# A change to a kernel

A Trainium2 kernel in Tile. Each change is traced through the code before it is run; then its result is given, and at the end why.

## The inputs

From the reference program:

~~~python
D_MODEL = 1024
BATCH = 1
SEQ = 512
DEPTH = 1
DEC_BATCH = 1
DEC_SEQ = 32
PAST_LEN = 1024
CHUNK = 64
D_HEAD = 64
H_A = 6
H_B = 6
H_M = 4
D_A = H_A * D_HEAD
D_B = H_B * D_HEAD
D_M = H_M * D_HEAD
D_MIX = D_A + D_B + D_M
A_LEFT_CHUNKS = 8
A_WINDOW = A_LEFT_CHUNKS * CHUNK
REL_CLIP = 256
H_IDX = 8
D_IDX = 32
TOPK_MAX = 256
N_MEM = 256
Q_BLOCK = 128
ROPE_THETA = 10000.0
EPS = 1e-6
ATTN_SCALE = D_HEAD ** -0.5
COL_SIZES = (D_A, D_A, D_A, D_A, D_B, D_B, D_B, D_B, D_M, D_M, H_IDX * D_IDX, D_IDX, H_IDX)
IN_COLS = sum(COL_SIZES)
kernel_name = 'hymba_chunk_band_dsa_memory_step'
_drawn_inputs = setup_inputs
def setup_inputs(seed: int = 0) -> dict:
    key = jax.random.key(seed)
    ks = jax.random.split(key, 18)
    nrm = lambda k, shape, scale=1.0: jax.random.normal(k, shape, jnp.float32) * scale
    a_rows = min(A_WINDOW, PAST_LEN)
    return {
        'x_prompt': nrm(ks[0], (BATCH, SEQ, D_MODEL)),
        'x_sample': nrm(ks[1], (DEC_BATCH, DEC_SEQ, D_MODEL)),
        'mem_prompt': nrm(ks[2], (BATCH, N_MEM, D_MODEL)),
        'cache_a_k': nrm(ks[3], (DEPTH, DEC_BATCH, a_rows, H_A, D_HEAD)),
        'cache_a_v': nrm(ks[4], (DEPTH, DEC_BATCH, a_rows, H_A, D_HEAD)),
        'cache_b_k': nrm(ks[5], (DEPTH, DEC_BATCH, PAST_LEN, H_B, D_HEAD)),
        'cache_b_v': nrm(ks[6], (DEPTH, DEC_BATCH, PAST_LEN, H_B, D_HEAD)),
        'cache_b_kidx': nrm(ks[7], (DEPTH, DEC_BATCH, PAST_LEN, D_IDX)),
        'cache_mem_k': nrm(ks[8], (DEPTH, DEC_BATCH, N_MEM, H_M, D_HEAD)),
        'cache_mem_v': nrm(ks[9], (DEPTH, DEC_BATCH, N_MEM, H_M, D_HEAD)),
        'norm_mix_g': 1.0 + nrm(ks[10], (DEPTH, D_MODEL), 0.02),
        'w_in': nrm(ks[11], (DEPTH, D_MODEL, IN_COLS), D_MODEL ** -0.5),
        'rel_bias_a': nrm(ks[12], (DEPTH, H_A, 2 * REL_CLIP + 1), 0.1),
        'norm_mem_g': 1.0 + nrm(ks[13], (DEPTH, D_MODEL), 0.02),
        'w_mem_kv': nrm(ks[14], (DEPTH, D_MODEL, 2 * D_M), D_MODEL ** -0.5),
        'w_out': nrm(ks[15], (DEPTH, D_MIX, D_MODEL), D_MIX ** -0.5),
        'norm_final_g': 1.0 + nrm(ks[16], (D_MODEL,), 0.02),
    }
def setup_inputs(seed=0):
    import zlib
    import numpy as np
    out = dict(_drawn_inputs(seed))
    spreads = {}
    factors = {'cache_a_k': 2.917,
     'norm_mix_g': 2.881,
     'rel_bias_a': 8.0,
     'norm_mem_g': 2.729,
     'norm_final_g': 2.857}
    for name, (base, spread) in spreads.items():
        noise = np.random.default_rng([zlib.crc32(name.encode()), seed]).standard_normal(out[name].shape)
        drawn = base * np.exp(spread * noise) if base else spread * noise
        out[name] = __import__('jax').numpy.asarray(drawn.astype(out[name].dtype))
    for name, factor in factors.items():
        out[name] = (out[name] * factor).astype(out[name].dtype)
    return out
~~~

## The kernel

This version passes the check below. Parts that the changes do not touch are left out, as marked.

~~~python
import heapq
from contextlib import ExitStack
import concourse.bass as bass
import concourse.tile as tile
from concourse import mybir
from concourse.masks import make_identity
from concourse._compat import with_exitstack
F32 = mybir.dt.float32
F32R = mybir.dt.float32r
BF16 = mybir.dt.bfloat16
AF = mybir.ActivationFunctionType
ALU = mybir.AluOpType
AX = mybir.AxisListType
PSUM = bass.MemoryType.PSUM
P = 128
S = 512
T = 32
N = S + T
D = 1024
NM = 256
PAST = 1024
NK = 8
NT = S // P
QA, KA, VA, GA, QB, KB, VB, GB, QM, GM, QI = 0, 384, 768, 1152, 1536, 1920, 2304, 2688, 3072, 3328, 3584
EPS = 1e-6
BIG = 1e30
TAKEN = -3e38
TOPK_P = 128
TOPK_S = 256
WV = (0, 2)
START = "wxwxwxwtwwrrrrwwrmmrr"
# ... lines 32 to 38 stand in the diff
        self.ready, self.used = {}, {}
        self.boxes = {}
        self.tables = {"exp": (AF.Exp, AF.Tanh)}
        self.table = None
        self.tasks = []
        self.seq = 0
        self.margin = 0.3
        self.time = 0.0
        self.window, self.busy, self.slow = 0.0, 0.0, True
        self.warm = None
    def cost(self, eng, op, outs, ins, kw):
        if eng == "PE":
            w = 1 if ins[0].dtype in (F32R, BF16) else 2 if op == "transpose" else 4
            n = outs[0].free_size() * w / 2400.0
            if op == "matmul" and ins[0].dtype == F32R:
                return 0.003 + max(n, 0.104)
            if "tile_position" in kw:
                return 0.04 + n * (0.25 if outs[0].shape[0] == T else 0.5)
            return 0.003 + n
        n = max(x.free_size() for x in outs[:1] + ins[:1])
        chip = ins and ins[0].space != PSUM
        if eng == "DVE":
            if op == "tensor_scalar" and chip and outs[0].dtype == F32 and "accum_out" not in kw:
                return 0.13 + n / 1920.0
            return (0.13 if op == "scalar_tensor_tensor" and chip else 0.07) + n / 960.0
        if eng == "ACT":
            t = 0.05 + 0.045 * bool(chip) + n / 1200.0 + (0.19 if "accum_out" in kw else 0)
            for table, fs in self.tables.items():
                if kw.get("func") in fs and self.table != table:
                    self.table = table
                    t += 1.3
            return t
        return 0.15 + n * (0.0034 if op == "tensor_scalar" else 0.0021)
    @staticmethod
    def lag(of, to):
        if of == to or of is None:
            return 0.127 if to == "DVE" else 0.09 if to == "POOL" else 0.0
        return 0.95 if of == "SP" else 0.26 if to == "PE" else 0.2 if of == "PE" else 0.06 if of == "POOL" else 0.15
    def box(self, x):
        key = (x.tensor.name, x.ap, x.offset)
        if key not in self.boxes:
# ... lines 80 to 85 left out
            for d in range(len(shape)):
                lo.append(at // step[d])
# ... lines 88 to 102 left out
    def had(self, x, eng=None):
# ... lines 104 to 106 left out
        return max((t + (self.lag(by, eng) if eng else 0.0) for w, t, by in self.ready.get(x.tensor.name, ())
                    if all(p[0] < q[1] and q[0] < p[1] for p, q in zip(w, b))), default=0.0)
# ... lines 109 to 117 left out
    def op(self, eng, op, outs, ins, kw):
# ... lines 119 to 132 left out
        for x in outs:
# ... lines 134 to 137 left out
            w[:] = [e for e in w if not all(q[0] <= p[0] and p[1] <= q[1] for p, q in zip(e[0], b))]
            w.append((b, end, eng))
        for x in outs + ins:
            n = x.tensor.name
            self.used[n] = max(end, self.used.get(n, 0.0))
    def now(self):
        return max(self.clk["PE"], self.time)
# ... lines 145 to 148 left out
    def soon(self):
        return self.now() + 0.25
    def spawn(self, gen):
        self.push(self.now(), gen)
# ... lines 153 to 155 left out
    def task(self):
        self.time, _, gen = heapq.heappop(self.tasks)
        t = next(gen, None)
        if t is not None:
            self.push(t, gen)
    def beside(self, t):
        n = 0
        while self.tasks and self.tasks[0][0] <= max(self.now(), t) and n < 100:
            self.task()
            n += 1
    def until(self, cond):
        n = 0
        while not cond():
            self.task()
            n += 1
            assert n < 20000
    def run(self, quanta):
        for need in quanta:
            self.beside(max(self.had(x, "PE") for x in need))
    def wait(self, cond):
        while not cond():
            yield self.soon()
class Timed:
    def __init__(self, line, name, engine):
        self.line, self.name, self.engine = line, name, engine
    def __getattr__(self, op):
        fn = getattr(self.engine, op)
        def call(*args, **kw):
            out = kw["out"] if "out" in kw else args[0]
            outs = [out] + ([kw["accum_out"]] if "accum_out" in kw else [])
            if op == "activation":
                kw = dict(kw, func=args[2])
            ins = list(args if "out" in kw else args[1:]) + [x for n, x in kw.items() if n not in ("out", "accum_out")]
            ins = [x for x in ins if isinstance(x, bass.AP)]
            if self.name == "PE" and self.line.warm is not None:
# ... lines 191 to 195 left out
class Slots:
    def __init__(self, line, pool):
        self.line, self.pool = line, pool
        self.names, self.bufs = {}, {}
    def tile(self, shape, dtype, tag=None, name=None, bufs=1):
        tag = tag or name
        free = self.free(tag)
        t = self.pool.tile(shape, dtype, tag=tag, name=name, bufs=bufs)
        self.bufs[tag] = bufs
        self.names.setdefault(tag, []).append(t.tensor.name)
        self.line.ready[t.tensor.name] = [(self.line.box(t), free, None)]
        self.line.used[t.tensor.name] = free
        return t
    def free(self, tag, k=1):
        names = self.names.get(tag, [])
        i = len(names) - self.bufs.get(tag, 1) + k - 1
        return self.line.used[names[i]] if 0 <= i < len(names) else 0.0
@with_exitstack
def hybrid_step(ctx: ExitStack, tc: tile.TileContext, a: dict):
    ctx.enter_context(tc.manual_schedule())
    nc = tc.nc
    line = Line()
    V, G, A, PE, DMA = (Timed(line, n, e) for n, e in (("DVE", nc.vector), ("POOL", nc.gpsimd), ("ACT", nc.scalar),
                                                       ("PE", nc.tensor), ("SP", nc.sync)))
    def pool(stack, name, side):
        return Slots(line, stack.enter_context(tc.tile_pool(name=name, bufs=1, side=side, reuse_waits="tile")))
    cp = pool(ctx, "cp", "left")
    wp = pool(ctx, "wp", "left")
    pp = Slots(line, ctx.enter_context(tc.tile_pool(name="pp", bufs=1, space=PSUM)))
    free_banks = list(range(8))
    held = {}
    def bank():
        b = min(free_banks, key=lambda b: pp.free(f"b{b}"))
        free_banks.remove(b)
        t = pp.tile([P, 512], F32, tag=f"b{b}", name="bank")
        held[t.tensor.name] = b
        return t
    def give(*tiles):
        free_banks.extend(held.pop(t.tensor.name) for t in tiles)
    def room(k=1):
        yield from line.wait(lambda: len(free_banks) >= k)
        while True:
            t = sorted(pp.free(f"b{b}") for b in free_banks)[k - 1]
            if t <= line.now():
                return
            yield t
            yield from line.wait(lambda: len(free_banks) >= k)
    def take(k):
        line.until(lambda: len(free_banks) >= k)
        return [bank() for _ in range(k)]
# ... lines 246 to 248 left out
    ka = cp.tile([P, NT, 384], F32, tag="ka", name="ka")
    va = cp.tile([P, NT, 384], F32, tag="va", name="va")
# ... lines 251 to 267 left out
    def least(out, *engines):
        now = line.now()
        return min(engines, key=lambda e: max(line.clk[e.name], now) + out.free_size() / rate[e.name])
# ... lines 271 to 287 left out
    def store_new(dst, nm):
        def when():
            yield from line.wait(lambda: nm in news)
# ... lines 291 to 300 left out
    NATURAL = {"i": (QI, 296), "ka": (KA, 384), "va": (VA, 384), "kb": (KB, 384), "qb": (QB, 384), "vb": (VB, 384)}
    TURNED = {"qa": QA, "ga": GA, "qm": QM, "gm": GM, "gb": GB}
    for nm in ("i",) + EARLY + LATE:
        if nm in NATURAL:
            c0, n = NATURAL[nm]
            parties.append((nm, len(w_list), n))
            w_cols(w_in, c0, c0 + n)
        elif nm in ("mk", "mv"):
# ... lines 309 to 320 left out
    used = {"next": 0, "done": 0}
# ... lines 322 to 324 left out
    def w_load():
        party = {p + j for _, p, _ in parties for j in range(NK // 2)}
        for i, (w, k, nk, lo, hi) in enumerate(w_list):
            yield from line.wait(lambda: allowed[0] > i and len(split) > i - 4 and (i - 4 not in party or i - 4 in met))
            yield wp.free("raw")
            raw = wp.tile([P, nk, hi - lo], F32, tag="raw", name="raw", bufs=4)
            DMA.dma_start(raw, w[k * P:(k + nk) * P, lo:hi].rearrange("(k p) n -> p k n", p=P))
            raws.append(raw)
    def w_split():
        at = {}
        for i in range(len(w_list)):
            far = i >= n_in + 3 and i % 2
            yield from line.wait(lambda: len(raws) > i and (not far or wq))
            pw, n = (rp, 4) if i < 4 else (wq[0], 2) if far else (wp, 3)
            mine = at.setdefault(n, [])
            yield from line.wait(lambda: len(mine) < n or used["done"] > mine[-n])
            mine.append(i)
            raw = raws[i]
            yield max(line.at(raw), pw.free("wl"))
# ... lines 344 to 348 left out
            split.append((wh, wl))
    def w_next(using=1):
        used["done"] = used["next"] + 1 - using
        line.until(lambda: len(split) > used["next"])
        used["next"] += 1
        return split[used["next"] - 1]
    def w_sample():
        for nm, i, n in parties:
            yield from line.wait(lambda: len(raws) > i + 1 and x_done[0] > 1)
# ... lines 358 to 360 left out
            for j in (0, 2):
                yield from line.wait(lambda: len(raws) > i + j + 1 and x_done[0] > j + 1)
# ... lines 363 to 368 left out
            if nm in ("kb", "vb"):
                yield from line.wait(lambda: 0 in over)
            out = (cp.tile([T, 384], F32, tag={"kb": "kaS", "vb": "vaS"}.get(nm, nm + "S"), name=nm + "S") if nm != "i"
# ... lines 372 to 377 left out
            yield from line.wait(lambda: NT in normed)
# ... lines 379 to 381 left out
            if nm in ("kb", "qb"):
# ... lines 383 to 396 left out
    def evict(acc, made, done, then, r0=None):
        for i in range(len(acc)):
            yield from line.wait(lambda: made[0] > i and (r0 is None or r0 + i in normed))
            yield max(line.at(acc[i]) - 0.1, 0 if r0 is None else line.at(rs[:, r0 + i:r0 + i + 1]))
            done(i, acc[i])
            give(acc[i])
        if then is not None:
            then()
    def group_n(xh, xl, n, tiles, done, then, r0, there):
        acc = take(tiles)
        made = [0]
        line.spawn(evict(acc, made, done, then, r0))
        for c in range(NK // 2):
            w = w_next()
            line.until(lambda: there[0] > c)
# ... lines 412 to 415 left out
    def group_t(done, then=None):
# ... lines 417 to 419 left out
        line.spawn(evict(acc, made, lambda j, p: done(slice(j * H, (j + 1) * H), p[:, 0:H]), then))
# ... lines 421 to 441 left out
    mTh = [cp.tile([P, 4, NM], F32R, tag=n, name="mTh") for n in ("qb", "vb")]
    mTl = [cp.tile([P, 4, NM], F32R, tag=n, name="mTl") for n in ("kb", "gate1")]
    gT = [cp.tile([P, NK], F32, name=n) for n in ("g_mix", "g_mem")]
    x_raw, x_done, m_raw, m_done, rows_in = [], [0], [], [0], []
    def x_load():
        c = len(x_raw)
        yield from line.wait(lambda: x_done[0] > c - 3)
# ... lines 449 to 452 left out
        x_raw.append(t)
    def m_load():
# ... lines 455 to 457 left out
        m_raw.append(t)
# ... lines 459 to 461 left out
        V.scalar_tensor_tensor(l, raw, g, f(h), op0=ALU.mult, op1=ALU.subtract)
    def x_split():
        for c in range(NK // 2):
            yield from line.wait(lambda: len(x_raw) > c)
# ... lines 466 to 471 left out
            G.tensor_tensor(xF[:, k, :], t[:, :, S:N], gT[0][:, k].unsqueeze(2).broadcast_to([P, 2, T]), op=ALU.mult)
            x_done[0] += 1
    def m_split():
        for k in range(NK):
            yield from line.wait(lambda: len(m_raw) > k // 4)
            t = m_raw[k // 4][:, k % 4, :]
            yield max(line.at(t, gT[1]), line.clk["ACT"])
            yield from part(mTh[k // 4][:, k % 4, :], mTl[k // 4][:, k % 4, :], t, gT[1][:, k:k + 1])
            m_done[0] += k % 2
    def rows_load():
        i = len(rows_in)
        src = a["x_prompt"] if i < NT else a["x_sample"] if i == NT else a["mem_prompt"]
        r0 = i * P if i < NT else 0 if i == NT else (i - NT - 1) * P
        n = T if i == NT else P
        if i <= NT:
            yield from line.wait(lambda: len(normed) > i - 2)
            t = rp.tile([P, D], F32, tag="nat", name="nat", bufs=2)
        else:
            t = cp.tile([P, D], F32, tag=("rank", "gate0")[i - NT - 1], name="nat")
        DMA.dma_start(t[:n], src[r0:r0 + n, :])
        rows_in.append(t)
    def norms():
        for i in range(NT + 1 + NM // P):
            yield from line.wait(lambda: len(rows_in) > i)
            n = T if i == NT else P
            t = rows_in[i]
            yield max(line.at(t), line.clk["ACT"])
            junk = (rp if i <= NT else cp).tile([P, D], BF16, tag="junk" if i <= NT else "q0", name="junk")
            A.activation(junk[:n], t[:n], AF.Square, scale=D ** -0.5, accum_out=ss[:n, i:i + 1])
            yield line.at(ss[:n, i:i + 1]) - 0.2
            G.tensor_scalar(ss[:n, i:i + 1], ss[:n, i:i + 1], EPS, None, op0=ALU.add)
            G.tensor_tensor(rs[:n, i:i + 1], ss[:n, i:i + 1], nhalf[:n], op=ALU.pow)
            G.tensor_scalar(r16[:n, i:i + 1], rs[:n, i:i + 1], 1.0 / 16, None, op0=ALU.mult)
            normed.add(i)
    def spread():
        yield from line.wait(lambda: NT in normed)
        yield line.at(rs)
        yield from room()
        p = bank()
        for t in range(NT):
            PE.transpose(p[:, t * P:(t + 1) * P], rs[:, t:t + 1].broadcast_to([P, P]), ident)
        either(rb[:, 0:S], p)
        give(p)
        yield from room()
        p = bank()
        PE.transpose(p[:, 0:T], rs[0:T, NT:NT + 1].broadcast_to([T, P]), ident[:T, :T])
        either(rb[:, S:N], p[:, 0:T])
        give(p)
        over["rb"] = True
    over = {}
    DMA.dma_start(gT[0], a["norm_mix_g"])
    line.until(lambda g=x_load(): next(g, 1) == 1)
    make_identity(nc, ident)
    G.memset(nhalf, -0.5)
    A.activation(m8[:, 0:1], nhalf, AF.Copy)
    idle = bank()
    def warm(until):
        fill, line.warm = line.warm, None
        while until - line.clk["PE"] > WARM:
            PE.matmul(idle[:, 0:P], ident, ident, start=True, stop=True)
        line.warm = fill
    line.warm = warm
    line.spawn(w_load())
    for g in (w_split(), w_sample(), x_split(), norms(), m_split(), spread()):
        line.spawn(g)
    def start():
        for what in START:
            if what == "w":
                allowed[0] += 1
                yield from line.wait(lambda: len(raws) >= allowed[0])
            elif what == "x":
                yield from x_load()
            elif what == "r":
                yield from rows_load()
            elif what == "m":
                m_load()
            elif what == "t":
                load_tables(32)
        DMA.dma_start(gT[1], a["norm_mem_g"])
        allowed[0] = len(w_list)
    G.memset(mb0, 0.0)
    G.memset(mb0[0:64, 64:128], BIG)
    ctab = {}
    for nm in ("cos32", "sin32", "cos64", "sin64"):
        d = int(nm[3:])
        tp = ro if d == 64 else ix
        ctab[nm] = tp.tile([P, NT, d], F32, name=nm)
        ctab[nm + "S"] = tp.tile([T, d], F32, name=nm + "S")
    def load_tables(d):
        for nm in (f"cos{d}", f"sin{d}"):
            DMA.dma_start(ctab[nm], a[nm][0:S].rearrange("(t p) d -> p t d", p=P))
            DMA.dma_start(ctab[nm + "S"], a[nm][S:N])
        def scale():
            for t in range(NT):
                yield from line.wait(lambda: t in normed)
# ... lines 567 to 570 left out
                over[d, t] = True
# ... lines 572 to 580 left out
        V.tensor_tensor(o2, v2, sv, op=ALU.mult)
# ... lines 582 to 587 left out
    def i_done(t, acc):
# ... lines 589 to 594 left out
        yield from line.wait(lambda: t in normed)
# ... lines 596 to 601 left out
        indexed.append(t)
    def index_group():
        acc = take(NT)
        for c in range(NK // 2):
            w = w_next()
            line.until(lambda: x_done[0] > c)
# ... lines 608 to 612 left out
    line.spawn(start())
    line.run(index_group())
    line.warm = None
    give(idle)
    ipx = ExitStack()
    ip = identR = None
    def index():
        nonlocal ip, identR
        yield from line.wait(lambda: len(indexed) == NT and NT in normed)
        p1.close()
        ip = pool(ipx, "ip", "right")
        identR = ip.tile([P, P], F32R, name="identR")
        V.tensor_copy(identR, ident)
        for g in (index_sample(), index_prompt(), picks()):
            line.spawn(g)
        load_tables(64)
    def stack4(dst, src, hi_slots, lo_slots):
        n = dst.shape[1]
        rows = dst.shape[0]
        b = src.unsqueeze(2).broadcast_to([rows, n, 2, 32])
        rounded(dst[:, :, hi_slots, :], b)
        tsub(V, dst[:, :, lo_slots, :], b, f(dst)[:, :, hi_slots, :])
    KQ = (slice(0, 2), slice(2, 4))
    QQ = (slice(0, 4, 2), slice(1, 4, 2))
    def stk(of, n=8):
        return ip.tile([P, n, 4, 32], F32R, tag="stk" + of, name="stk", bufs=2 if of == "P" else 1)
    def flat(t, i):
        return t[:, i, :, :].rearrange("p s d -> p (s d)")
    def relu_of(ps_, n, of):
        r = ip.tile([P, 512], F32, tag="r" + of, name="r", bufs=3 if of == "P" else 2)
        A.activation(r[:, 0:n], ps_[:, 0:n], AF.Relu)
        return r
    scored_to = [0]
    def picks():
        for t in range(1, NT):
            yield from line.wait(lambda: scored_to[0] >= t)
            y = ysel[t]
            for _ in range(TOPK_P // 8):
                yield line.idle(V)
# ... lines 652 to 658 stand in the diff
        kst = stk("P")
        stack4(kst[:, 0:NT], rot[:, :, 8, :], *KQ)
        qst = {1: stk("P")}
        stack4(qst[1], rot[:, 1, 0:8, :], *QQ)
        yield line.at(kst)
        yield from room()
        p = bank()
        for t in range(NT):
            PE.transpose(p[:, t * P:(t + 1) * P].bitcast(F32R), flat(kst, t), identR)
        KS = ip.tile([P, S], F32R, name="KS")
        rounded(KS, p)
        give(p)
        for t in range(1, NT):
            n = P * (t + 1)
            yield line.at(qst[t])
            QS = ip.tile([P, 8, P], F32R, tag="QS", name="QS", bufs=2)
            for i in range(2):
                yield from room()
                p = bank()
                for j in range(4):
                    PE.transpose(p[:, j * P:(j + 1) * P].bitcast(F32R), flat(qst[t], 4 * i + j), identR)
                either(QS[:, 4 * i:4 * i + 4, :], p.rearrange("p (j c) -> p j c", j=4))
                give(p)
            if t + 1 < NT:
                qst[t + 1] = stk("P")
                stack4(qst[t + 1], rot[:, t + 1, 0:8, :], *QQ)
            yield line.at(QS)
            y = ysel[t]
            for h in range(8):
                yield max(ip.free("rP") - 0.3, line.idle(A))
                yield from room()
                p = bank()
                PE.matmul(p[:, 0:n], QS[:, h, :], KS[:, 0:n], start=True, stop=True)
                r = relu_of(p, n, "P")
                give(p)
                if h == 0:
                    V.tensor_scalar(y, r[:, 0:n], wI[:, t, 0:1], None, op0=ALU.mult)
                else:
# ... lines 697 to 699 left out
        over["index"] = True
    def index_sample():
# ... lines 702 to 704 left out
        yield from line.wait(lambda: "i" in news)
# ... lines 706 to 709 left out
        qsS = stk("S")
# ... lines 711 to 736 left out
        for k0, n in ((0, 512), (512, 512), (1024, T)):
# ... lines 738 to 740 left out
            for g in range(2):
                p = bank()
                PE.matmul(p[:, 0:n], QSs[:, g * P:(g + 1) * P], KSs[:, k0:k0 + n], start=True, stop=True)
                rs.append(relu_of(p, n, "S"))
# ... lines 745 to 763 left out
        over["index_s"] = True
# ... lines 765 to 773 left out
    def sample_choice():
# ... lines 775 to 777 left out
        V.tensor_scalar(dig, dig, 5, None, op0=ALU.logical_shift_right)
# ... lines 779 to 784 left out
        def passed(of, bias, least_, scale=1.0):
            yield line.at(bias)
            A.activation(junkS, of, AF.Sign, bias=bias, accum_out=s_)
# ... lines 788 to 794 left out
        def flips(of):
            V.tensor_scalar(flp, of, 31, None, op0=ALU.arith_shift_right)
            V.tensor_scalar(flp, flp, -1, 0x7fffffff, op0=ALU.bitwise_xor, op1=ALU.bitwise_and)
        V.memset(thr, 0)
        V.tensor_scalar(neg, dig, 30, None, op0=ALU.logical_shift_left)
        flips(neg)
        V.tensor_tensor(neg, neg, flp, op=ALU.bitwise_xor)
# ... lines 802 to 815 left out
        yield from line.wait(lambda: count["scored"] >= NT)
        rank = cp.tile([P, NKS], F32, tag="rank", name="rank")
        work = rank[:, 0:HS]
        V.scalar_tensor_tensor(neg, thr, 0, flp, op0=ALU.bitwise_or, op1=ALU.bitwise_xor)
# ... lines 820 to 822 left out
        V.tensor_scalar(junkS, ysS, t, None, op0=ALU.is_gt, op1=ALU.add, accum_out=c)
# ... lines 824 to 829 left out
        V.tensor_tensor(m, m, tr_, op=ALU.min)
        V.tensor_scalar(c, c, float(TOPK_S), 1.0, op0=ALU.is_ge, op1=ALU.subtract)
        V.scalar_tensor_tensor(m, c, 3.4e38, m, op0=ALU.mult, op1=ALU.add)
        V.tensor_tensor(t, t, m, op=ALU.max)
        yield line.idle(V)
        V.tensor_scalar(junkS, ysS, t, None, op0=ALU.is_gt, op1=ALU.add, accum_out=c)
# ... lines 836 to 838 left out
        V.scalar_tensor_tensor(rank, ysS, t, rank, op0=ALU.is_equal, op1=ALU.mult)
        V.memset(cut, 2048.5)
        V.scalar_tensor_tensor(tr_, digf, 1024.0, cut, op0=ALU.mult, op1=ALU.subtract)
# ... lines 842 to 850 left out
        V.tensor_scalar(ysS, ysS, t, BIG, op0=ALU.is_le, op1=ALU.mult)
        yield line.idle(V)
        V.scalar_tensor_tensor(ysS, rank, cut, ysS, op0=ALU.is_le, op1=ALU.mult)
        over["choice"] = True
    line.spawn(index())
    def project(nm, dst, out_p, out_s):
        def done(t, acc):
            if nm in ("kb", "qb"):
                rope(dst[:, t, :].rearrange("p (h d) -> p h d", d=64), acc[:, 0:384], P, 6, 64,
                     ctab["cos64"][:, t, :], ctab["sin64"][:, t, :])
            else:
                scaled(dst[:, t, :], acc[:, 0:384], rs[:, t:t + 1])
        def finish():
            if out_p:
                store_rows(a[out_p], dst)
                store_new(a[out_s], nm)
            over[nm] = True
        return group_n(xTh, xTl, 384, NT, done, finish, 0, x_done)
    gated = set()
    def gate(nm):
        m, i = "abm".index(nm[1]), int(nm[2])
        def rest(g):
            yield from line.wait(lambda: ap is not None and left["tg"] > 0)
            left["tg"] -= 1
            yield line.at(g) - 0.2
            t = ap.tile([P, N // 2], F32, tag="tg", name="tg", bufs=2)
            A.activation(t, g, AF.Tanh, scale=0.5)
            yield line.at(t) - 0.2
            if least(g, V, G) is V:
                V.scalar_tensor_tensor(g, t, 1.0, g, op0=ALU.add, op1=ALU.mult)
            else:
                G.tensor_tensor(t, t, g, op=ALU.mult)
                G.tensor_tensor(g, t, g, op=ALU.add)
            left["tg"] += 1
            left[m] -= 1
            if left[m] == 0:
                gated.add(m)
        def done(sl, p):
            g = gates[m][:, i, sl]
            V.tensor_tensor(g, p, rb[:, sl], op=ALU.mult)
            line.spawn(rest(g))
        return group_t(done)
    left = {0: 6, 1: 6, 2: 4, "tg": 2}
    def queries(nm):
        qT, i = queried["abm".index(nm[1])], int(nm[2])
        def done(sl, p):
            V.scalar_tensor_tensor(qT[:, i, sl], p, -0.125, rb[:, sl], op0=ALU.mult, op1=ALU.mult)
        return group_t(done, lambda: over.update({nm: True}))
    def memory(nm, dst, out):
        def done(t, acc):
            scaled(dst[:, t, :], acc[:, 0:256], rs[:, NT + 1 + t:NT + 2 + t])
        def finish():
# ... lines 903 to 913 stand in the diff
                    queried[m] = cp.tile([P, n, N], F32, tag=f"q{m}", name="queried")
            if nm[0] == "g":
                line.run(gate(nm))
            elif nm[0] == "q" and nm != "qb":
                line.until(lambda: "rb" in over)
                line.run(queries(nm))
# ... lines 920 to 927 stand in the diff
        nk = nn + (T if kn is not None else 0)
        if kn is not None:
            yield line.at(kn)
            yield from room()
            p = bank()
            for hp, k in enumerate(kt):
                PE.transpose(p[:, hp * T:(hp + 1) * T], kn[:, hp * P:(hp + 1) * P], ident[:T, :T])
            for hp, k in enumerate(kt):
                either(k[:, nn:nk], p[:, hp * T:(hp + 1) * T])
            give(p)
        yield line.at(qT, *kt)
        yield from room(3)
        o_ps = bank()
        for g0 in range(0, nh, 4):
            hs = list(range(g0, min(g0 + 4, nh)))
            rows = T * len(hs)
            z = zin(g0, rows)
            yield line.at(z)
            if mix == 0:
                V.tensor_scalar(z[0:rows], z[0:rows], -1.0, None, op0=ALU.mult)
            st = cp.tile([P, 8], F32, tag="stS", name="stS", bufs=2)
            np_ = 0
            for k0 in range(0, nk, 512):
                n = min(512, nk - k0)
                yield from room()
                sc = bank()
                for j, h in enumerate(hs):
                    r = 64 * (h % 2)
                    PE.matmul(sc[T * j:T * j + T, 0:n], qT[r:r + 64, h // 2, -T:], kt[h // 2][r:r + 64, k0:k0 + n], start=True, stop=True,
                              tile_position=(r, T * j))
                if mix != 2:
                    V.tensor_tensor_reduce(z[0:rows, k0:k0 + n], in0=sc[0:rows, 0:n], in1=z[0:rows, k0:k0 + n],
                                           scale=1.0, scalar=3e38, op0=ALU.add,
                                           op1=ALU.min, accum_out=st[0:rows, np_:np_ + 1])
                    src = z
                    give(sc)
                else:
                    V.tensor_reduce(st[0:rows, 0:1], sc[0:rows, 0:n], axis=AX.X, op=ALU.min)
# ... lines 966 to 978 left out
            for k0 in range(0, nk, 512):
# ... lines 980 to 982 left out
                for i, b in enumerate(range(k0, min(k0 + 512, nk), P)):
                    w = min(P, nk - b)
                    PE.transpose(p[0:w, i * rows:(i + 1) * rows], z[0:rows, b:b + w], ident[0:rows, 0:rows])
                    bw.append((b // P, i, w))
# ... lines 987 to 1007 left out
        yield from line.wait(lambda: mix in gated)
# ... lines 1009 to 1012 left out
        V.scalar_tensor_tensor(ov, o_ps[:, 0:m * T].rearrange("p (m c) -> p m c", m=m), 0.5, gates[mix][:, :, S:N],
# ... lines 1014 to 1017 left out
        over[mix] = True
    def load_cache(tags, nb, src):
        out = []
        for i, tag in enumerate(tags):
            yield cp.free(tag)
            c = cp.tile([P, nb, src.shape[1]], F32, tag=tag, name="cache")
            DMA.dma_start(c, src[i * nb * P:(i + 1) * nb * P, :].rearrange("(b p) c -> p b c", p=P))
            out.append(c)
        return out
    def sample_a():
        yield from line.wait(lambda: all(n in over for n in ("qa0", "qa1", "qa2", "mk", "mv")) and "ka" in news and "va" in news)
        kt = cp.tile([P, 3, N], F32, tag="gate1", name="keysA")
        DMA.dma_start(kt[:, :, 0:S], a["cache_a_k"].rearrange("(m p) n -> p m n", p=P))
        t = cp.tile([P, 3 * S], F32, tag="qb", name="tmpA")
        z = t[:, 0:N]
        cav = yield from load_cache(("vb",), 4, a["cache_a_v"])
# ... lines 1034 to 1036 left out
        yield from sample(0, 6, 4, [kt[:, m, :] for m in range(3)], cav, queried[0], news["ka"], news["va"],
                          (t[:, N:N + S], t[:, N + S:]), zin)
    def sample_m():
        yield from line.wait(lambda: all(n in over for n in ("qm0", "qm1", "mk", "mv")))
        t = cp.tile([P, 6 * NM], F32, tag="kb", name="cacheM")
        ckv = t[:, 0:4 * NM].rearrange("p (b c) -> p b c", b=4)
        for i, nm in enumerate(("cache_mem_k", "cache_mem_v")):
# ... lines 1044 to 1048 left out
    oT = [None] * 3
    ap = oax = None
    p2 = ExitStack()
    def attention():
        nonlocal ap, oax
        yield from line.wait(lambda: all(n in over for n in ("index", "index_s", "ka", "va")) and NT + NM // P in normed)
# ... lines 1055 to 1057 left out
        oT[0] = oax.tile([P, 3, S], F32R, name="oAh"), oax.tile([P, 3, S], F32R, name="oAl")
# ... lines 1059 to 1062 left out
    def split_k(src, w, sub):
        k = ap.tile([P, 2, S], F32R, tag="k", name="k")
# ... lines 1065 to 1070 left out
    def split_q(src, scale, sub):
        q = ap.tile([P, 2, S], F32R, tag="q", name="q")
        l = ap.tile([P, S], F32R, tag="ql", name="ql")
        for e, r in enumerate(HEADS):
            rounded(q[r, e, :], src[r], scale)
        for e, r in enumerate(HEADS):
            yield line.at(q[r, e, :]) - 0.3
            if scale == 1.0:
                tsub(sub, l[r], src[r], f(q)[r, e, :])
            else:
                sub.scalar_tensor_tensor(l[r], src[r], scale, f(q)[r, e, :], op0=ALU.mult, op1=ALU.subtract)
            least(l[r], V, G).tensor_copy(q[HEADS[1 - e], e, :], f(q)[r, e, :])
        return q, l
    def turned_pair(nat, hp, then):
        w = nat.shape[1] * P
        yield line.at(nat[:, :, hp * P:(hp + 1) * P])
        yield from room()
        p = bank()
        for t in range(nat.shape[1]):
            PE.transpose(p[:, t * P:(t + 1) * P], nat[:, t, hp * P:(hp + 1) * P], ident)
        out = yield from then(p[:, 0:w], w)
        give(p)
        return out
    def keys_of(nat, hp):
        return turned_pair(nat, hp, lambda p, w: split_k(p, w, V))
    def both(*gens):
        out = [None] * len(gens)
        def go(i, g):
            out[i] = yield from g
        for i, g in enumerate(gens):
            line.spawn(go(i, g))
        yield from line.wait(lambda: all(out))
        return out
    def scores(outs, pair, t, n):
        (q, l), (k,) = pair.q, pair.k
# ... lines 1106 to 1113 left out
    places = dict(PLACES)
    class Pair:
        def __init__(self, m, hp, prep, v):
            self.m, self.hp, self.prep, self.v = m, hp, prep, v
            self.q = self.needs = None
        def finish(self, o_ps, sl):
            n = sl.stop - sl.start
            h, l = oT[self.m]
            yield line.at(o_ps) - LAG
            o = ap.tile([P, P], F32, tag="o", name="o", bufs=2)
            V.scalar_tensor_tensor(o[:, 0:n], o_ps[:, 0:n], 0.5, gates[self.m][:, self.hp, sl], op0=ALU.mult,
                                   op1=ALU.mult)
            give(o_ps)
            yield line.at(o) - LAG
            rounded(h[:, self.hp, sl], o[:, 0:n])
            yield line.at(h)
            tsub(G, l[:, self.hp, sl], o[:, 0:n], f(h)[:, self.hp, sl])
    class Masked:
        def __init__(self, pair, t, subtrahend):
            self.pair, self.t, self.sub, self.n = pair, t, subtrahend, P * (t + 1)
# ... lines 1134 to 1136 left out
        def begin(self):
# ... lines 1138 to 1140 left out
            scores([x[:, 0:self.n] for x in sc], self.pair, self.t, self.n)
# ... lines 1142 to 1183 left out
        def mix(self, pts, o):
            last = self.n // P - 1
            for b in range(last + 1):
                for e in range(2):
                    c = (2 * self.pair.hp + e) * 64
                    PE.matmul(o[64 * e:64 * e + 64, 0:P], self.pair.v()[:, b, c:c + 64],
                              pts[e][:, b * P:(b + 1) * P], start=(b == 0), stop=(b == last), tile_position=(0, 64 * e))
    class Memory(Masked):
        def __init__(self, pair, t, w):
            self.pair, self.t, self.n, self.w = pair, t, NM, w
            self.sl = slice(t * P, (t + 1) * P)
            self.narrow = True
        def score(self, sc):
            for e in range(2):
                yield line.at(sc[e]) - LAG
                V.tensor_reduce(self.st[:, e:e + 1], sc[e][:, 0:NM], axis=AX.X, op=ALU.min)
            for e in range(2):
                yield line.at(self.st[:, e:e + 1]) - LAG
                self.exp(e, sc[e][:, 0:NM])
                give(sc[e])
    units = []
    count = {"scored": 0, "turned": 0, "mixed": 0, "done": 0}
    def attend(i):
        u = units[i]
        pair = u.pair
        zs = [j for j in range(i) if units[j].w == u.w]
        yield from line.wait(lambda: not zs or count["turned"] > zs[-1])
        if pair.q is None:
            yield from line.wait(pair.needs)
            pair.q, pair.k = yield from pair.prep()
        yield line.at(*pair.q, *pair.k)
        yield from room(2)
        sc = u.begin()
        count["scored"] += 1
        if i + 1 < len(units):
            line.spawn(attend(i + 1))
        yield from u.score(sc)
        yield from u.norm()
        w, k = (4, 1) if u.narrow else (u.w, 2)
        yield from line.wait(lambda: count["turned"] >= i and places[w] >= k)
# ... lines 1224 to 1230 stand in the diff
        u.mix(pts, o)
        places[w] += k
        count["mixed"] += 1
        yield from pair.finish(o, u.sl)
        count["done"] += 1
    def upto(n):
        return lambda: count["done"] >= n
    nbs = {}
    def biases():
        for h in range(6):
            yield from line.wait(lambda: count["scored"] >= 4 * (h // 2 - 1) + 1 if h > 1 else True)
            if h % 2 == 0:
                t = cp.tile([P, 2, S], F32, tag="rank", name="nb") if h == 0 else oax.tile([P, 2, S], F32, tag="oM" + "hl"[h // 4], name="nb")
            nb = t[:, h % 2, :]
            DMA.dma_start(nb, a["bias_p"][:, h, :])
            if h % 2:
                yield line.at(t)
                V.tensor_scalar(t, t, -1.0, None, op0=ALU.mult)
                yield line.at(t) - 0.2
                G.memset(t[0:64, :, S - 64:S], BIG)
# ... lines 1251 to 1256 stand in the diff
        units += [Masked(pair, t, lambda e, t, n, hp=hp: nbs[2 * hp + e][:, S - n:S]) for t in range(NT)]
    for hp in range(2):
        pair = Pair(2, hp, lambda hp=hp: both(split_q(queried[2][:, hp, 0:S], 1.0, G), keys_of(mk, hp)), lambda: mv)
# ... lines 1260 to 1275 stand in the diff
    line.until(upto(n_am))
# ... lines 1277 to 1283 stand in the diff
        DMA.dma_start(xr[t], a["x_prompt"][t * P:(t + 1) * P, :])
    DMA.dma_start(xr[NT], a["x_sample"])
    def sample_b():
# ... lines 1287 to 1296 stand in the diff
        yield from line.wait(lambda: "choice" in over and all(n in news for n in ("kb", "qb", "vb")))
        z2 = cp.tile([P, NKS], F32, tag="rank", name="z2")
        V.tensor_copy(z2[0:2 * T], ysS[0:2 * T])
        yield from room()
        qbS = sp.tile([P, 3, T], F32, name="qbS")
        p = bank()
        for hp in range(3):
            PE.transpose(p[:, hp * T:(hp + 1) * T], news["qb"][:, hp * P:(hp + 1) * P], ident[:T, :T])
        rounded(qbS, p[:, 0:3 * T].rearrange("p (m c) -> p m c", m=3), -0.125)
        give(p)
        yield from sample(1, 6, 8, [t[:, 0:NKS] for t in kt], cbv, qbS, news["kb"], news["vb"],
                          pts + [kt[2][:, NKS:]],
                          lambda g0, rows: z2 if g0 else ysS)
    line.spawn(sample_b())
    def out_part(parts, c0, n, done, order):
        ws = [w_next(1 + i) for i in range(len(parts))]
        for t in order:
            acc, = take(1)
            for i, ((m, k0, nk, p0, pn), (wh, wl)) in enumerate(zip(parts, ws)):
                o = acc[:, p0:p0 + pn]
                yield (wh, wl) + ((oS[:, k0:k0 + nk, :],) if t == NT else
                                  tuple(x[:, :, t * P:(t + 1) * P] for x in oT[m]))
                for k in range(nk):
                    st = k == 0 and (i == 0 or parts[i - 1][3] != p0)
                    en = k == nk - 1 and (i == len(parts) - 1 or parts[i + 1][3] != p0)
                    if t == NT:
                        for w in (wh, wl):
                            PE.matmul(o[0:2 * T], oS[:, k0 + k, :], w[:, k, :], start=(st and w is wh),
                                      stop=(en and w is wl))
                    else:
                        h, l = oT[m]
                        hh, ll = h[:, k, t * P:(t + 1) * P], l[:, k, t * P:(t + 1) * P]
                        PE.matmul(o, hh, wh[:, k, :], start=st, stop=False)
                        PE.matmul(o, ll, wh[:, k, :], start=False, stop=False)
                        PE.matmul(o, hh, wl[:, k, :], start=False, stop=en)
            line.spawn(evict([acc], [1], lambda _, p, t=t: residual(t, p, c0, n), lambda t=t: done(t)))
    def residual(t, acc, c0, n):
        x = xr[t][:, c0:c0 + n]
        for r in ((0, T) if t == NT else (0,)):
            V.tensor_tensor(x, acc[r:r + x.shape[0], 0:n], x, op=ALU.add)
    for c0 in range(0, D, 256):
        line.run(out_part(((0, 0, 3, 0, 256), (2, 6, 2, 0, 256)), c0, 256, lambda t: None, (0, 1, 2, 3, NT)))
    line.until(lambda: 1 in over and count["done"] == len(units))
# ... lines 1340 to 1365 left out
    for c0 in range(0, D, 512):
        line.run(out_part(((1, 3, 3, 0, 256), (1, 3, 3, 256, 256)), c0, 512, lambda t, c0=c0: line.spawn(settle(t, c0)),
# ... lines 1368 to 1370 left out
_OUTS = [
    ("y_prompt", (S, D), (1, S, D)), ("y_sample", (T, D), (1, T, D)),
    ("new_a_k_p", (S, 384), (1, 1, S, 6, 64)), ("new_a_v_p", (S, 384), (1, 1, S, 6, 64)),
    ("new_b_k_p", (S, 384), (1, 1, S, 6, 64)), ("new_b_v_p", (S, 384), (1, 1, S, 6, 64)),
    ("new_b_kidx_p", (S, 32), (1, 1, S, 32)),
# ... lines 1376 to 1380 left out
def _layout(inputs):
    import numpy as np
    two_d = {
        "x_prompt": (S, D), "x_sample": (T, D), "mem_prompt": (NM, D), "cache_a_v": (S, 384), "cache_b_v": (PAST, 384),
        "cache_mem_v": (NM, 256), "w_in": (D, 3880), "w_mem_kv": (D, 512), "w_out": (D, D), "norm_final_g": (D,),
    }
    turned = {
        "cache_a_k": (S, 384), "cache_b_k": (PAST, 384), "cache_b_kidx": (PAST, 32), "cache_mem_k": (NM, 256),
        "norm_mix_g": (NK, P), "norm_mem_g": (NK, P),
    }
    arrays = {n: np.ascontiguousarray(np.asarray(inputs[n]).reshape(s)) for n, s in two_d.items()}
    arrays.update((n, np.ascontiguousarray(np.asarray(inputs[n]).reshape(s).T)) for n, s in turned.items())
# ... lines 1393 to 1395 left out
    d = np.clip((S - P) + np.arange(P)[:, None] - np.arange(S)[None, :], -256, 256) + 256
    arrays["bias_p"] = np.ascontiguousarray(table[:, d].transpose(1, 0, 2))
    d = np.clip(S + np.arange(T)[:, None] - np.arange(N)[None, :], -256, 256) + 256
    arrays["bias_s"] = np.ascontiguousarray(table[:, d].reshape(6 * T, N))
    pos = np.concatenate([np.arange(S), PAST + np.arange(T)]).astype(np.float32)
# ... lines 1401 to 1407 left out
def _build(arrays):
# ... lines 1409 to 1411 left out
    for name, v in arrays.items():
        args[name] = nc.dram_tensor(f"in_{name}_dram", v.shape, mybir.dt.from_np(v.dtype), kind="ExternalInput").ap()
    for i, (name, shape, _) in enumerate(_OUTS):
# ... lines 1415 to 1418 left out
def kernel(**inputs):
# ... lines 1420 to 1422 left out
    r = _run(nc, [{f"in_{k}_dram": v for k, v in arrays.items()}], core_ids=[0])
    return tuple(r.results[0][f"out_{i}_dram"].reshape(full) for i, (_, _, full) in enumerate(_OUTS))
~~~

## The check

Each version is built for the chip and then run in the instruction-level simulator with its race detector on. The run must end, and the outputs must be finite and agree with the reference within bounds. A version can fail by a data race, a semaphore race, a deadlock, NaN or inf, wrong values, a read of memory that it has not written, or a refusal by the build. The simulator fills memory that was never written with NaN and refuses most reads of bytes that still belong to an earlier tile. Tile gives a tile its slot at its first write; tiles of one tag take their slots in the order in which the code first writes them, while other ready work may be reordered; a deadlock over slots is found when the kernel is built.

## Change 1, to the kernel above

~~~diff
--- before.py
+++ after.py
@@ -32,7 +32,7 @@
 LAG = 0.2
 WARM = 0.7
 EARLY = ("ka", "va", "mk", "mv", "qa0", "qa1", "qa2", "ga0", "ga1", "ga2", "qm0", "qm1", "gm0", "gm1")
-LATE = ("gb0", "kb", "gb1", "qb", "gb2", "vb")
+LATE = ("gb0", "kb", "qb", "vb", "gb1", "gb2")
 class Line:
     def __init__(self):
         self.clk = dict.fromkeys(("PE", "DVE", "ACT", "POOL", "SP", "DMA"), 0.0)
@@ -652,7 +652,6 @@
                 V.max(m8, y)
                 V.match_replace(out=y, in_to_replace=m8, in_values=y, imm_value=TAKEN)
             V.tensor_scalar(y, y, 0.9 * TAKEN, BIG, op0=ALU.is_gt, op1=ALU.mult)
-        yield from line.wait(lambda: "kb" in over and "qb" in over and "vb" in over)
         over["picks"] = True
     def index_prompt():
         store_rows(a["new_b_kidx_p"], rot[:, :, 8, :])
@@ -903,11 +902,14 @@
             store_rows(a[out], dst)
             over[nm] = True
         return group_n(mTh, mTl, 256, NM // P, done, finish, NT + 1, m_done)
+    natural = {"ka": ka, "va": va}
     def projections(order):
         for nm in order:
             m = "abm".find(nm[1])
             if nm[0] in "qg" and nm != "qb" and gates[m] is None:
                 line.until(lambda: NT + NM // P in normed and (m == 0 or m_done[0] == NK // 2))
+                if m == 1:
+                    line.until(lambda: 0 in over)
                 n = (3, 3, 2)[m]
                 gates[m] = cp.tile([P, n, N], F32, tag=f"gate{m}", name="gate")
                 if m != 1:
@@ -920,8 +922,11 @@
             elif nm[0] == "m":
                 line.run(memory(nm, mk if nm == "mk" else mv, f"new_mem_{nm[1]}_p"))
             else:
+                if nm not in natural:
+                    line.until(lambda: (2 if nm == "kb" else 0) in over)
+                    natural[nm] = cp.tile([P, NT, 384], F32, tag=nm, name=nm)
                 of = f"new_{nm[1]}_{nm[0]}"
-                line.run(project(nm, {"ka": ka, "va": va}.get(nm) or of_b[nm], None if nm == "qb" else of + "_p", of + "_s"))
+                line.run(project(nm, natural[nm], None if nm == "qb" else of + "_p", of + "_s"))
     def sample(mix, nh, nb, kt, cv, qT, kn, vn, pts, zin):
         kt0 = (0, 3, 6)[mix]
         nn = nb * P
@@ -1224,7 +1229,8 @@
         places[w] -= k
         pts = yield from u.turn()
         count["turned"] += 1
-        yield from line.wait(lambda: count["mixed"] >= i and count["done"] >= i - 1 and oT[pair.m] is not None and pair.m in gated)
+        yield from line.wait(lambda: count["mixed"] >= i and count["done"] >= i - 1 and oT[pair.m] is not None
+                             and pair.m in gated and (pair.m != 1 or "vb" in over))
         yield line.at(*pts)
         yield from room()
         o = bank()
@@ -1251,6 +1257,8 @@
                 nbs.update({h - 1: t[:, 0, :], h: t[:, 1, :]})
         yield from line.wait(lambda: count["scored"] >= 12)
         oT[2] = oax.tile([P, 2, S], F32R, tag="oMh", name="oMh"), oax.tile([P, 2, S], F32R, tag="oMl", name="oMl")
+        yield from line.wait(lambda: count["mixed"] >= 12)
+        oT[1] = cp.tile([P, 3, S], F32R, tag="ka", name="oBh"), cp.tile([P, 3, S], F32R, tag="va", name="oBl")
     for hp in range(3):
         pair = Pair(0, hp, lambda hp=hp: both(split_q(queried[0][:, hp, 0:S], 1.0, G), keys_of(ka, hp)), lambda: va)
         pair.needs = lambda hp=hp: 2 * hp + 1 in nbs and f"qa{hp}" in over
@@ -1260,16 +1268,13 @@
         pair.needs = lambda hp=hp: f"qm{hp}" in over and "mk" in over and "mv" in over
         units += [Memory(pair, t, 2 + t % 3) for t in range(NT)]
     n_am = len(units)
-    of_b = {}
     for hp in range(3):
-        pair = Pair(1, hp, lambda hp=hp: both(turned_pair(of_b["qb"], hp, lambda p, w: split_q(p, -0.125, V)), keys_of(of_b["kb"], hp)),
-                    lambda: of_b["vb"])
-        pair.needs = lambda: "picks" in over
+        pair = Pair(1, hp, lambda hp=hp: both(turned_pair(natural["qb"], hp, lambda p, w: split_q(p, -0.125, V)), keys_of(natural["kb"], hp)),
+                    lambda: natural["vb"])
+        pair.needs = lambda: all(n in over for n in ("picks", "kb", "qb"))
         units += [Masked(pair, t, lambda e, t, n: (mb0 if t == 0 else ysel[t])[:, 0:n]) for t in range(NT)]
     line.spawn(attention())
     projections(EARLY)
-    line.until(lambda: 0 in over and 2 in over)
-    of_b.update((nm, cp.tile([P, NT, 384], F32, tag=nm, name=nm)) for nm in ("kb", "qb", "vb"))
     projections(LATE)
     line.until(lambda: 1 in gated and all(n in over for n in ("kb", "qb", "vb")))
     rox.close()
@@ -1277,7 +1282,6 @@
     xpx.close()
     ob = pool(ctx, "ob", "left")
     wq.append(pool(ctx, "wq", "left"))
-    oT[1] = (ob.tile([P, 3, S], F32R, name="oBh"), ob.tile([P, 3, S], F32R, name="oBl"))
     xr = [ob.tile([P, D], F32, name=f"xr{t}") for t in range(NT - 1)]
     xr += [cp.tile([P, D], F32, tag="gate2", name="xr3"), cp.tile([T, D], F32, tag="q2", name="xrS")]
     for t in range(NT):
@@ -1287,10 +1291,7 @@
         sp = pool(p2, "sp", "right")
         kt = [sp.tile([P, NKS], F32, name="keysB")]
         pts = [cp.tile([P, S], F32, tag=tag, name="ptS") for tag in ("mk", "mv")]
-        for tag in ("ka", "va"):
-            yield cp.free(tag)
-            t = cp.tile([P, 3 * S], F32, tag=tag, name="keysB")
-            kt.append(t)
+        kt += [ob.tile([P, 3 * S], F32, name=f"keysB{i}") for i in range(1, 3)]
         for m, t in enumerate(kt):
             DMA.dma_start(t[:, 0:PAST], a["cache_b_k"][m * P:(m + 1) * P, :])
         cbv = yield from load_cache(("gate0", "q0"), 4, a["cache_b_v"])
~~~

### Trace

1. The diff, hunk by hunk:
 - `LATE` becomes gb0, kb, qb, vb, gb1, gb2, which changes the weight order.
 - `picks` no longer waits for kb, qb and vb before `over["picks"]`.
 - `projections` uses `natural = {"ka": ka, "va": va}`. It waits for `0 in over` before tag `gate1` is taken for mix 1, and creates kb, qb and vb tiles one by one, kb after `2 in over` and qb/vb after `0 in over`.
 - `attend` adds `(pair.m != 1 or "vb" in over)` before a mix.
 - `biases` waits for `count["mixed"] >= 12`, then puts `oT[1]` on cp tags `ka` and `va`.
 - The mix-1 pairs read `natural`; their `needs` names picks, kb and qb. `of_b` and the joint wait for 0 and 2 go.
 - `oT[1]` leaves `ob`; `keysB1` and `keysB2` move from tags `ka`/`va` into `ob`.

2. The weight order. Both the list builder (`for nm in ("i",) + EARLY + LATE`) and `projections(LATE)` walk the same tuple, and `w_next` hands out `split` in list order, so each projection still receives its own weight. `parties` holds only natural names, in the order i, ka, va, kb, qb, vb before and after. Could three adjacent parties starve each other? `w_load` holds entry i until `i - 4 in met` for party entries. `w_sample` meets them using raws, and its kb wait `0 in over` is already true once gb0 has passed. Party kb needs raws up to p+3, which need only entries up to p-1 split and met. Nothing circular shows; the bodies of `w_sample` are partly left out.

3. Tag `gate1`. Its tiles in code order are `mTl[1]`, then `keysA` in `sample_a`, then `gates[1]`. If `gates[1]` came before `keysA`, the order would be broken. gb0 now runs `line.until(lambda: 0 in over)`, and `over[mix] = True` is the last line of `sample`, after all reads of `keysA`. Does `over[0]` need anything from LATE? `sample_a` needs qa0..2, mk, mv, `news["ka"]` and `news["va"]`. Its end needs `0 in gated`, from ga0..2. All of these are EARLY, and `rest` needs `ap`, from `attention()`, which asks for index, index_s, ka and va. No cycle.

4. Tags kb, qb, vb. Tag kb: `mTl[0]`, `cacheM` of `sample_m`, then `natural["kb"]`, created after `2 in over`. Tag qb: `mTh[0]`, `tmpA`, then natural, after `0 in over`. Tag vb: `mTh[1]`, `cav`, then natural, after `0 in over`. `mTh`/`mTl` serve only mk and mv, which both samples wait for. Other keys of `over` are strings or tuples such as `over[d, t]`, so the integers 0 and 2 come only from `sample`. Each wait matches the user of its own tag.

5. Could kb be projected before its tables? `rope` reads `ctab["cos64"]`, loaded by `load_tables(64)` in `index()`. `over[0]` implies `ap` is set, hence `over["index"]`, and the task that sets that is spawned just before `load_tables(64)` in the same uninterrupted stretch. The scaling lines are left out, but the implication from `0 in over` was the one that preceded LATE before as well.

6. The removed wait in `picks`. It guarded kb, qb and vb for the B pairs. First B unit, i = 20 (12 A units plus 8 memory units): `pair.needs` asks for picks, kb and qb, and `prep` reads `natural["qb"]` and `natural["kb"]`. `over["kb"]` is set in `finish`, called after all evictions are emitted, so both tiles exist and are written. The third read, `natural["vb"]`, happens in `u.mix` through `pair.v()`, after the new `"vb" in over`. The middle unit 25 and the last unit 31 pass the same line. All three guards have a replacement.

7. B units now run beside the projections of vb, gb1 and gb2. Can a B unit hold PSUM banks while it waits for them? `group_n` does `acc = take(4)` of 8 banks, `group_t` takes its own. In `attend`, the wait for `"vb" in over` and `pair.m in gated` stands before `yield from room()` and `o = bank()`, so the output bank is not held there. The transposed `pts` are in SBUF, limited by `places[w] -= k`. Unit 21 may turn while unit 20 waits; unit 22 needs `places[w] >= k`, which is tested after `score` and `norm`. For Memory, `score` gives its banks; Masked's `score` and the `turn` bodies are left out, yet memory units could equally wait there on gate 2 or `oT[2]`. `gated` for 1 needs gb0..2 and their `rest`, using SBUF `tg` tiles under `left["tg"]`, independent of B attention. On the printed lines the waits form no loop.

8. `oT[1]` on tags ka and va. Sizes: ka is NT × 384 = 1536 fp32, 6144 bytes per partition; [P, 3, 512] is also 1536 words. Who reads `ka` and `va` last? `ka` is read by `keys_of(ka, hp)` in the prep of pairs hp = 0, 1, 2 and by its store; `va` by `u.mix` through `lambda: va` and by its store. `attend` mixes in order (`count["mixed"] >= i`), and `count["mixed"] += 1` follows the mix, so mixed = 12 means units 0..11, all the A units, have emitted their reads of `va`. Pair 2's keys came before unit 8's scores. Sample A uses `news["ka"]`, which lives under another tag. The stores were spawned in `finish`, before `over["ka"]`. The first write of `oBh`, in unit 20's `finish`, therefore comes after every printed reader, and Tile orders the slot.

9. Does anything take tags ka or va after that? The old `sample_b` loop did; it is removed, so the chain is ka then oBh, va then oBl. Lines 1340 to 1365 with `settle` are left out; no printed line names those tags. `biases` reaching its new wait is safe: at the mix wait units 0..11 ask for `oT[0]` and gate 0, the `nbs` entries that their `needs` name are set before the new wait, and `oT[2]` is assigned before the wait, so memory units do not hang on it.

10. `oT[1]` readers: the last `out_part` calls with m = 1, after `count["done"] == len(units)`. It is a pair like the others, F32R, and `rounded`/`tsub` write both halves. Its creation also precedes xpx.close, harmlessly: B units no longer need `ob` for it.

11. `keysB1`/`keysB2` in `ob`: 2 × 6144 bytes, exactly what `oBh` and `oBl` took there, so no growth. `sample_b` is spawned after `ob = pool(...)`. Reads: `t[:, 0:NKS]` with `t[:, 0:PAST]` from DMA and the last 32 columns written in `sample` by `either(k[:, nn:nk], ...)`; `kt[2][:, NKS:]` is 1536 - 1056 = 480 words of scratch, the same shape as before. The distinct names give distinct tags, so neither waits on the other.

12. Closing pools. `line.until(1 in gated and kb, qb, vb in over)` still precedes `rox.close()`, and xpx closes after it and `upto(n_am)`. gb1 and gb2 weights come after vb's party, so `w_load` forces vb's entries to be met first; the sample's reads of xF are not left later than before.

13. Weighing. The riskiest new access is the write of `oT[1]` over `ka`/`va`, closed by `count["mixed"] >= 12` and the removal of the tag's other user. Next is the earlier B start, closed by the three names split between `needs` and the mix wait. The remaining doubt is in unseen `turn` and `settle` lines. The forecast is that the version passes.

Verdict before the run: it passes the check (chance of passing: 82 in 100).

### Result

The version passed the check.

## Why change 1 passed

A near version deadlocked:

~~~text
DeadlockException: Deadlock detected!
Tile bank_4099 (needed by I-4101, InstMatmult from kernel.py::194) is waiting for a slot of tag 'b6' of pool 'pp' (bufs=1); all of that tag's slots are held by bank_4025.
Tile keysB_4009 (needed by I-4031, InstTensorCopy from kernel.py::194) is waiting for a slot of tag 'keysB' (without tag= or offset=, a tile's tag is its name) of pool 'ob' (bufs=1); all of that tag's slots are held by keysB_4008.
If the tiles on a line above must be live at the same time, raise bufs= for their tag or give some of them another tag.
  line 1428, in kernel: nc = _build(arrays)
  line 1422, in _build: with tile.TileContext(nc) as tc:
~~~

From that version to this one:

~~~diff
--- before.py
+++ after.py
@@ -33,5 +33,5 @@
 WARM = 0.7
 EARLY = ("ka", "va", "mk", "mv", "qa0", "qa1", "qa2", "ga0", "ga1", "ga2", "qm0", "qm1", "gm0", "gm1")
-LATE = ('gb0', 'kb', 'qb', 'gb1', 'vb', 'gb2')
+LATE = ("gb0", "kb", "qb", "vb", "gb1", "gb2")
 class Line:
     def __init__(self):
@@ -519,10 +519,5 @@
         give(p)
         over["rb"] = True
-    class DD(dict):
-        def __setitem__(self,k,v):
-            dict.__setitem__(self,k,v); print('FLAG',k,round(line.now()) if isinstance(k,(str,int)) else '')
-        def update(self,d):
-            for k,v in d.items(): self[k]=v
-    over = DD()
+    over = {}
     DMA.dma_start(gT[0], a["norm_mix_g"])
     line.until(lambda g=x_load(): next(g, 1) == 1)
@@ -1297,5 +1292,5 @@
         kt = [sp.tile([P, NKS], F32, name="keysB")]
         pts = [cp.tile([P, S], F32, tag=tag, name="ptS") for tag in ("mk", "mv")]
-        kt += [ob.tile([P, 3 * S], F32, name="keysB") for _ in range(2)]
+        kt += [ob.tile([P, 3 * S], F32, name=f"keysB{i}") for i in range(1, 3)]
         for m, t in enumerate(kt):
             DMA.dma_start(t[:, 0:PAST], a["cache_b_k"][m * P:(m + 1) * P, :])
~~~

The place that could most easily have broken is the pair of key tiles moved into `ob`. `sample_b` needs all three entries of `kt` live together: each is loaded by `DMA.dma_start(t[:, 0:PAST], ...)` and all go to one `sample(1, ...)` call. The line that keeps this right is `kt += [ob.tile([P, 3 * S], F32, name=f"keysB{i}") for i in range(1, 3)]`: a tile without a tag takes its name as tag, so `keysB1` and `keysB2` own one slot each.

The near version wrote `name="keysB"` twice in `ob`. `Slots.tile` passes `bufs=1`, so both shared one slot. The message says so: `keysB_4009` waits for the slot of tag 'keysB' of pool 'ob', held by `keysB_4008`, which the same sample still has to read. The wait for `b6` held by `bank_4025` is likely a consequence, work queued behind the stuck key write. The first `keysB` is in `sp`, another pool, so it does not collide.

The rule is in the message and the code. The other edits, the `LATE` order and the removed printing dictionary, are not named by the message; neither was run alone.

The early `oT[1]` on `ka`/`va` is kept right by the order of the mixes: a slot is given at the first write, which stands in unit 20's `finish`, and `attend` lets that unit mix only at `count["mixed"] >= i`, after units 0 to 11 have read `va`. The wait for `count["mixed"] >= 12` places the `tile()` calls and agrees with that order.

On a chip. No chip run of this version is shown, and a pass in the simulator leaves that open.

The trace in hindsight. The forecast was right. Step 11 decided it: "The distinct names give distinct tags, so neither waits on the other", exactly what the near version lacked. Its numbers recount: 3 × 512 fp32 are 6144 bytes per partition, and 1536 - 1056 leaves 480 words. Step 8's count holds too: 3 pairs of 4 A units give indices 0 to 11.

Step 13 ranked the `oT[1]` write and the B start as riskiest and left the `ob` names out.

Steps 2, 5, 7 and 9 rested partly on left-out lines (`w_sample`, the scaling, `turn`, `settle`); the pass settles those doubts for the build and simulator only.

To carry over. When tiles that must be live together move into a pool whose helper defaults to `bufs=1`, check that each has its own tag or that `bufs=` is raised for the tag they share, remembering that a name given without a tag is the tag.
